# A change to a kernel

A Trainium2 kernel in raw Bass. Each change is traced through the code before it is run; then its result is given, and at the end why.

## The inputs

From the reference program:

~~~python
D_MODEL = 1024
BATCH = 1
SEQ = 512
DEPTH = 2
DEC_BATCH = 8
DEC_SEQ = 8
PAST_LEN = 2048
PAGE_SIZE = 128
N_A = DEPTH // 2
N_B = DEPTH - N_A
CONV_WIDTH = 31
D_FF = 4 * D_MODEL
PLE_DIM = 256
N_HEADS = 8
QK_NOPE = 128
QK_ROPE = 64
V_HEAD = 128
KV_LORA = 512
Q_LORA = 768
ROPE_THETA = 10000.0
Q_BLOCK = 128
EPS = 1e-6
SM_SCALE = (QK_NOPE + QK_ROPE) ** -0.5
kernel_name = 'yoco_conformer_mla_decoder_step'
_drawn_inputs = setup_inputs
def setup_inputs(seed: int = 0) -> dict:
    key = jax.random.key(seed)
    ks = iter(jax.random.split(key, 48))
    def nrm(shape, scale):
        return jax.random.normal(next(ks), shape, jnp.float32) * scale
    def gain(shape):
        return 1.0 + nrm(shape, 0.05)
    n_pages = PAST_LEN // PAGE_SIZE
    n_used = DEC_BATCH * n_pages
    n_phys = n_used + n_used // 4
    page_table = jax.random.permutation(next(ks), n_phys)[:n_used].reshape(DEC_BATCH, n_pages).astype(jnp.int32)
    return {
        'x_prompt': nrm((BATCH, SEQ, D_MODEL), 1.0),
        'x_sample': nrm((DEC_BATCH, DEC_SEQ, D_MODEL), 1.0),
        'state_conv': nrm((N_A, DEC_BATCH, CONV_WIDTH - 1, D_MODEL), 1.0),
        'cache_kv_latent': nrm((n_phys, PAGE_SIZE, KV_LORA), 1.0),
        'cache_k_rope': nrm((n_phys, PAGE_SIZE, QK_ROPE), 1.0),
        'page_table': page_table,
        'p_prompt': nrm((DEPTH, BATCH, SEQ, PLE_DIM), 1.0),
        'p_sample': nrm((DEPTH, DEC_BATCH, DEC_SEQ, PLE_DIM), 1.0),
        'norm_mix_pre': gain((DEPTH, D_MODEL)),
        'norm_mix_post': gain((DEPTH, D_MODEL)),
        'norm_ff_pre': gain((DEPTH, D_MODEL)),
        'norm_ff_post': gain((DEPTH, D_MODEL)),
        'conv_pw1': nrm((N_A, D_MODEL, 2 * D_MODEL), D_MODEL ** -0.5),
        'conv_dw': nrm((N_A, CONV_WIDTH, D_MODEL), CONV_WIDTH ** -0.5),
        'conv_dw_bias': nrm((N_A, D_MODEL), 0.01),
        'conv_ln_g': gain((N_A, D_MODEL)),
        'conv_ln_b': nrm((N_A, D_MODEL), 0.01),
        'conv_pw2': nrm((N_A, D_MODEL, D_MODEL), D_MODEL ** -0.5),
        'kv_in_norm': gain((D_MODEL,)),
        'w_dkv': nrm((D_MODEL, KV_LORA + QK_ROPE), D_MODEL ** -0.5),
        'kv_norm': gain((KV_LORA,)),
        'w_uk': nrm((KV_LORA, N_HEADS, QK_NOPE), KV_LORA ** -0.5),
        'w_uv': nrm((KV_LORA, N_HEADS, V_HEAD), KV_LORA ** -0.5),
        'w_dq': nrm((N_B, D_MODEL, Q_LORA), D_MODEL ** -0.5),
        'q_norm': gain((N_B, Q_LORA)),
        'w_uq': nrm((N_B, Q_LORA, N_HEADS * (QK_NOPE + QK_ROPE)), Q_LORA ** -0.5),
        'w_o': nrm((N_B, N_HEADS * V_HEAD, D_MODEL), (N_HEADS * V_HEAD) ** -0.5),
        'w_up': nrm((DEPTH, D_MODEL, D_FF), D_MODEL ** -0.5),
        'w_down': nrm((DEPTH, D_FF, D_MODEL), D_FF ** -0.5),
        'ple_proj': nrm((DEPTH, PLE_DIM, D_MODEL), PLE_DIM ** -0.5),
        'ple_gate': nrm((DEPTH, D_MODEL, D_MODEL), D_MODEL ** -0.5),
    }
def setup_inputs(seed=0):
    import zlib
    import numpy as np
    out = dict(_drawn_inputs(seed))
    spreads = {}
    factors = {'conv_dw_bias': 2.947, 'conv_ln_b': 6.042}
    for name, (base, spread) in spreads.items():
        noise = np.random.default_rng([zlib.crc32(name.encode()), seed]).standard_normal(out[name].shape)
        drawn = base * np.exp(spread * noise) if base else spread * noise
        out[name] = __import__('jax').numpy.asarray(drawn.astype(out[name].dtype))
    for name, factor in factors.items():
        out[name] = (out[name] * factor).astype(out[name].dtype)
    return out
~~~

## The kernel

This version passes the check below. Parts that the changes do not touch are left out, as marked.

~~~python
from contextlib import ExitStack
import numpy as np
import concourse.bass as bass
from concourse import mybir
F32 = mybir.dt.float32
F32R = mybir.dt.float32r
I32 = mybir.dt.int32
ACT = mybir.ActivationFunctionType
ALU = mybir.AluOpType
AX = mybir.AxisListType
P = 128
D = 1024
KT = D // P
TP, TS = 512, 64
T = TP + TS
H = T // 2
NS, TQ = 8, 8
CW = 31
FF = 4 * D
FC = 4
NCH = FF // P // FC
PLE = 256
NH, DN, DR, DV = 8, 128, 64, 128
CL, QL = 512, 768
PAGES, PAGE = 16, 128
EPS = 1e-6
SCALE = (DN + DR) ** -0.5
NEG = -1e30
RING, WRING = 4, 2
SLOT = 4 * (CL + DR)
WSLOT = 2048
VP = TP + CW - 1
VSQ = TQ + CW - 1
VW = VP + NS * VSQ
class Order:
    def __init__(self, keys):
        self.at = {k: n + 1 for n, k in enumerate(keys)}
    def __call__(self, *key):
        return self.at[key]
# ... lines 40 to 44 left out
PARTS, KIND = [], []
# ... lines 46 to 53 left out
LANDED = [16 * sum(PARTS[g % RING:g + 1:RING]) for g in range(len(PARTS))]
# ... lines 55 to 88 left out
BANKS = 4
# ... lines 90 to 98 left out
def decoder_step(nc, io):
    with ExitStack() as ctx:
        def sb(name, shape, dt=F32):
            return ctx.enter_context(nc.sbuf_tensor(name, shape, dt))
        def sem(name):
            return ctx.enter_context(nc.semaphore(name))
        bank = [ctx.enter_context(nc.psum_tensor(f"bank{i}", [P, 512], F32)) for i in range(8)]
        X = sb("X", [P, KT, T])
        AH, AL = sb("AH", [P, KT, T], F32R), sb("AL", [P, KT, T], F32R)
        BH, BL = sb("BH", [P, FC, T], F32R), sb("BL", [P, FC, T], F32R)
        Y = sb("Y", [P, KT, T])
        RAW = sb("RAW", [P, RING, SLOT])
        WH, WL = sb("WH", [P, WRING, WSLOT], F32R), sb("WL", [P, WRING, WSLOT], F32R)
        R1, R2 = sb("R1", [P, 2, H]), sb("R2", [P, 2, H])
        acc, sq = sb("acc", [P, 2, H]), sb("sq", [P, 2, H])
        scaled, prod = sb("scaled", [P, 2, H]), sb("prod", [P, 2, H])
        root = sb("root", [P, 2, H])
        ident, ones = sb("ident", [P, P]), sb("ones", [P, P])
# ... lines 117 to 120 left out
        S = sb("S", [P, 8064])
        V = S[:, 0:KT * VW].rearrange("p (m c) -> p m c", m=KT)
        v0 = KT * VW
        state_out = S[:, v0:v0 + 1024].rearrange("p (b c) -> p b c", b=2)
        x_stage = S[:, v0:v0 + D]
        taps_stage = RAW[:, 2, 0:D]
        state_stage = RAW[:, 3, 0:2 * D].rearrange("p (g n) -> p g n", g=2)
        yflat = Y[:, :, :].rearrange("p m t -> p (m t)")
        p_stage = S[:, 0:5 * PLE].rearrange("p (b c) -> p b c", b=5)
        QR = S[:, 0:2304].rearrange("p (j t) -> p j t", j=4)
# ... lines 131 to 141 stand in the diff
        vn = root[:, :, :].rearrange("p a b -> p (a b)")[:, 0:TP]
        ukT = acc[:, :, :].rearrange("p a b -> p (a b)")[:, 0:TP]
        PB = [prod[:, :, :].rearrange("p a b -> p (a b)")[:, 0:TP],
              scaled[:, :, :].rearrange("p a b -> p (a b)")[:, 0:TP]]
# ... lines 146 to 152 stand in the diff
        consts, ones_set, vecs, x_in, x_stage_in = sem("consts"), sem("ones_set"), sem("vecs"), sem("x_in"), sem("x_stage_in")
        turned, unturned = sem("turned"), sem("unturned")
        sq_done, acc_done, sum_done, root_done, rstd_done = (sem("sq_done"), sem("acc_done"), sem("sum_done"),
                                                             sem("root_done"), sem("rstd_done"))
        row_step = sem("row_step")
        a_hi, a_lo, x_done, sc_done = sem("a_hi"), sem("a_lo"), sem("x_done"), sem("sc_done")
        xg_done, y_out = sem("xg_done"), [sem("y_out0"), sem("y_out1")]
        out_sem = sem("out_sem")
# ... lines 161 to 166 left out
        conv_step, v_done, gate_sig = sem("conv_step"), sem("v_done"), sem("gate_sig")
# ... lines 168 to 172 left out
        relu_done, sq_relu, u_hi, u_lo = sem("relu_done"), sem("sq_relu"), sem("u_hi"), sem("u_lo")
# ... lines 174 to 180 left out
        def unit_end(phase, h):
            last = {"pw1": 2, "pw2": 2, "dkv": 1, "dq": 2, "uq": 2, "wo": 2, "gate0": 2, "gate1": 2,
# ... lines 183 to 186 left out
        read_before = {"sw": "pw1", "ff0": "pw2", "kv": "gate0", "mx": "dkv", "cq": "dq", "ff1": "wo"}
        gain_of = {"x0": "mix_pre0", "ff0": "ff_pre0", "g0": None, "kv": "kv_in", "mx": "mix_pre1",
                   "cq": "q_norm", "ff1": "ff_pre1", "g1": None, "sw": None}
        tokens = [(b * P, P) for b in range(4)] + [(TP, TS)]
        SLABS = {n: s for n, s, *_ in PHASES}
# ... lines 192 to 198 stand in the diff
                return x_done, XU(*key)
            if st == "sw":
                return sw_val, KT * h + m + 1
            return (ck_val, 4 * h + m + 1) if st == "ck" else (a_lo, A(*key))
        kvt_done, kvt_used = sem("kvt_done"), sem("kvt_used")
        v_mm, v_used, uk_mm, uk_used, ql_mm, ql_used = (sem("v_mm"), sem("v_used"), sem("uk_mm"), sem("uk_used"),
                                                        sem("ql_mm"), sem("ql_used"))
# ... lines 206 to 217 stand in the diff
        block = ctx.enter_context(nc.Block())
        def cache_loads(sp):
            g0 = RAW0["cache"]
            with sp.Fori(0, NS) as i:
                sp.dma_start(table[:], io["page_table"][bass.ds(i, 1), :]).then_inc(table_in, 16)
                sp.wait_ge(table_in, 16)
                sp.sem_clear(table_in)
                for j in range(RING):
                    pages = [sp.value_load(table[0:1, 4 * j + q:4 * j + q + 1], min_val=0,
                                           max_val=io["cache_kv_latent"].shape[0] - 1) for q in range(4)]
                    sp.wait_ge(pe_read_raw, 1 + j + RING * i)
                    sp.wait_ge(ones_set, 1)
# ... lines 230 to 240 stand in the diff
        def _(sp):
            def put(g, parts, dst_slot, i=None, per=0):
                for dst, src in parts:
                    sp.dma_start(dst, src).then_inc(landed[g % RING], 16)
            def slot(g, a, b):
                return RAW[:, g % RING, a:b]
            def cols(w, kt, c0, n):
                return w.rearrange("(k p) n -> p k n", p=P)[:, :, c0:c0 + n] if kt else None
            def free(g, i=0):
                kind, j = KIND[g - RING]
                if kind == "cache":
                    sp.wait_ge(pe_read_raw, 4 + j + 1)
# ... lines 253 to 263 left out
            def mlp(layer, phase):
                up = io["w_up"][layer].rearrange("(k p) (c n) -> p c k n", p=P, n=256)
                down = io["w_down"][layer].rearrange("(c k p) n -> p c k n", p=P, k=FC)
                g0, d0 = RAW0[phase], DENSE0[phase]
# ... lines 268 to 344 left out
            for j in range(6):
# ... lines 346 to 349 left out
                for n, h in enumerate(heads):
                    sp.dma_start(dst[:, :, n * (e1 - e0):(n + 1) * (e1 - e0)], uq[:, :, h, e0:e1])\
                        .then_inc(landed[g % RING], 16)
            for j in range(4):
                g = RAW0["kvh"] + j
                free(g)
                for n, w in enumerate((io["w_uk"], io["w_uv"])):
                    sp.dma_start(slot(g, 1024 * n, 1024 * n + 1024).rearrange("p (k n) -> p k n", k=4),
                                 w.rearrange("(k p) h n -> p k (h n)", p=P)[:, :, 256 * j:256 * j + 256])\
# ... lines 359 to 365 stand in the diff
                free(g)
                sp.dma_start(slot(g, 0, WSLOT).rearrange("p (k n) -> p k n", k=4),
                             io["w_uv"].rearrange("(k p) h n -> p k (h n)", p=P)[:, :, 512 * j:512 * j + 512])\
                    .then_inc(landed[g % RING], 16)
            dense("wo", io["w_o"][0], KT, 256)
            sp.wait_ge(a_lo, A("o", 1, NH - 1))
            load_p(1)
# ... lines 373 to 378 stand in the diff
            g, k, j = dense_slabs[d]
            return 1024 if (k, j) == ("dkv", 2) else floats.get(k, 2048)
        def landed_at(d):
            g = dense_slabs[d][0]
            return landed[g % RING], LANDED[g]
# ... lines 384 to 389 left out
        def _(act):
# ... lines 391 to 468 left out
            for h in range(2):
# ... lines 470 to 473 left out
                for m in range(KT):
# ... lines 475 to 478 left out
                    nc.scalar.activation(prod[:, n % 2, :], scaled[:, SC("sw", h, m) % 2, :], ACT.Sigmoid,
                                         bias=gain("ln_b", m), scale=gain("ln_g", m)).then_inc(sw_sig, 1)
# ... lines 481 to 495 left out
            def mlp(layer):
# ... lines 497 to 517 left out
                for e in range(4):
                    kt, part = e // 2, e % 2
# ... lines 520 to 592 left out
            for hd in range(NH):
# ... lines 594 to 599 left out
                def exp(qb):
# ... lines 601 to 605 left out
                    nc.scalar.activation(PB[n % 2][:, 0:w], bank[4 + n % 2][:, 0:w], ACT.Exp, scale=SCALE,
                                         bias=tiny[:, c + 1:c + 2], accum_out=tiny[:, c + 2:c + 3]).then_inc(s_exp, 1)
# ... lines 608 to 624 left out
                pt(2)
                pt(3)
                act.wait_ge(pv_mm, hd + 1)
# ... lines 628 to 643 stand in the diff
            for hd in range(NH):
                if hd % 4 == 0:
                    hi(DENSE0["uv"] + hd // 4 + 1)
                act.wait_ge(uv_mm, hd + 1)
                nc.scalar.activation(AH[:, hd, TP:T], bank[hd % 4][:, 0:TS], ACT.Copy).then_inc(a_hi, 1)
# ... lines 649 to 667 left out
        def _(pool):
# ... lines 669 to 673 left out
            def add(st, h, m, src, own=True):
# ... lines 675 to 684 left out
                else:
                    pool.wait_ge(acc_done, ACC(st, h, m - 1))
                    nc.gpsimd.tensor_tensor(acc[:, h, :], acc[:, h, :], src, ALU.add).then_inc(acc_done, 1)
            def scale(st, h, m, src):
# ... lines 689 to 693 left out
                    pool.wait_ge(s, v)
                nc.gpsimd.tensor_tensor(scaled[:, SC(st, h, m) % 2, :], src, R2[:, h, :], ALU.mult).then_inc(sc_done, 1)
# ... lines 696 to 703 stand in the diff
                for m in range(KT):
                    add("x0", h, m, None)
            pool.wait_ge(unturned_v, 13)
            pool.wait_ge(unturned_a, 13)
            with pool.Fori(0, 2) as i:
                for j in range(4):
# ... lines 710 to 712 left out
                    nc.gpsimd.tensor_tensor(vm[:, 0, CW - 1:CW - 1 + H], scaled[:, 0, :], prod[:, 0, :], ALU.mult)\
                        .then_inc(v_done, 1)
# ... lines 715 to 788 left out
            nc.gpsimd.tensor_copy(CS[:, :, :], CK[:, :, TP:T]).then_inc(cs_done, 1)
            lo_steps("uq")
            lo_steps("kvh")
            lo_steps("uv")
# ... lines 793 to 806 stand in the diff
            def link(ins):
                steps[0] += 1
                ins.then_inc(dve_step, 1)
                dve.wait_ge(dve_step, steps[0])
# ... lines 811 to 926 left out
            def mlp(layer):
# ... lines 928 to 944 left out
                for e in range(4):
                    kt, part = e // 2, e % 2
# ... lines 947 to 1007 left out
            def rotate(n, t):
                dve.wait_ge(rot_done, n + 1)
                for b, c0, c1 in ((6, 0, TP), (7, TP, T)):
                    nc.vector.tensor_tensor(flat["prod"][:, c0:c1], bank[b][:, 0:c1 - c0], SIN[:, c0:c1], ALU.mult)\
                        .then_inc(rope_step, 1)
                nc.vector.tensor_tensor(t, t, COS, ALU.mult).then_inc(rope_step, 1)
                dve.wait_ge(rope_step, 4 * n + 3)
                nc.vector.tensor_tensor(t, t, flat["prod"][:, 0:T], ALU.add).then_inc(rope_step, 1)
# ... lines 1016 to 1018 left out
            for n, (h, m) in enumerate(pairs + pairs[:8]):
                u = UNIT0["uq"] + n
                dve.wait_ge(unit_done, u + 1)
                dst = half(Y, m, h) if n < 16 else half(QR, m, h)
                nc.vector.tensor_copy(dst, bank[u % BANKS][:, 0:H]).then_inc(bank_free, 1)
# ... lines 1024 to 1032 stand in the diff
                dve.wait_ge(v_mm, hd + 1)
                if hd:
                    dve.wait_ge(pv_mm, hd)
# ... lines 1036 to 1039 left out
                nc.vector.tensor_copy(ukT, bank[2][:, 0:CL]).then_inc(uk_used, 1)
# ... lines 1041 to 1044 left out
                def top(qb):
# ... lines 1046 to 1055 left out
                def norm(qb):
# ... lines 1057 to 1061 left out
                    nc.vector.tensor_scalar(PB[n % 2][:, 0:w], PB[n % 2][:, 0:w], tiny[:, c + 3:c + 4], None,
                                            ALU.mult).then_inc(p_ready, 1)
# ... lines 1064 to 1068 left out
                top(3)
                norm(2)
                norm(3)
                dve.wait_ge(a_hi, A("o", 0, hd))
                nc.vector.tensor_tensor(AL[:, hd, 0:TP], bank[7][:, 0:TP], AH[:, hd, 0:TP].bitcast(F32), ALU.subtract)\
# ... lines 1074 to 1123 stand in the diff
            for hd in range(NH):
                dve.wait_ge(a_hi, A("o", 1, hd))
                nc.vector.tensor_tensor(AL[:, hd, TP:T], bank[hd % 4][:, 0:TS], AH[:, hd, TP:T].bitcast(F32),
                                        ALU.subtract).then_inc(a_lo, 1)
# ... lines 1128 to 1136 left out
        def _(pe):
            def three(out, wsl, hl, first, last, kslices):
                (wh, wl), (xh, xl) = wsl, hl
                nc.tensor.matmul(out, wh, xh, start=first, stop=False)
                nc.tensor.matmul(out, wh, xl, start=False, stop=False)
                return nc.tensor.matmul(out, wl, xh, start=False, stop=last)
# ... lines 1143 to 1198 left out
                    ins = nc.tensor.transpose(dst[:, 0:NG], flat["prod"][0:NG, 0:P], ident[0:NG, 0:NG])
# ... lines 1200 to 1236 left out
            for e, (m, g) in enumerate(STATES):
# ... lines 1238 to 1240 left out
                for q in range(4):
                    if m is None:
                        rows = V[:, 4 * g + q, TP:VP]
                    else:
                        a = VP + (4 * g + q) * VSQ + TQ
                        rows = V[:, m, a:a + CW - 1]
# ... lines 1247 to 1255 left out
            def mlp(layer):
# ... lines 1257 to 1284 left out
                for e in range(4):
                    kt, part = e // 2, e % 2
# ... lines 1287 to 1318 left out
            for j in range(6):
# ... lines 1320 to 1333 left out
                if j < 5:
# ... lines 1335 to 1339 left out
                    for c in range(4):
                        nc.tensor.transpose(bank[4][0:n, c * P:(c + 1) * P], CK[:, c, t0:t0 + n], ident[:, :])
                    nc.tensor.transpose(bank[5][0:n, 0:DR], KR[0:DR, t0:t0 + n], ident[0:DR, 0:DR])\
                        .then_inc(kv_turned, 1)
            pe.wait_ge(bank_free, freed(u - 1))
            for j in range(4):
# ... lines 1346 to 1354 stand in the diff
            for hd in range(NH):
                d = DENSE0["kvh"] + hd // 2
                slot = RAW[:, (RAW0["kvh"] + hd // 2) % RING]
# ... lines 1358 to 1392 left out
                def scores(qb):
                    n, w = 4 * hd + qb, (qb + 1) * P
                    if n >= 2:
                        pe.wait_ge(s_exp, n - 1)
                    r0 = DR * (hd % 2)
                    q = slice(qb * P, (qb + 1) * P)
                    dst = bank[4 + n % 2][:, 0:w]
                    nc.tensor.matmul(dst, Y[:, hd, q], kT[:, 0:w], start=True, stop=False)
                    nc.tensor.matmul(dst, QR[r0:r0 + DR, hd // 2, q], KR[r0:r0 + DR, 0:w], start=False, stop=True)\
                        .then_inc(s_mm, 1)
                def turn(qb):
                    n = 4 * hd + qb
                    pe.wait_ge(p_ready, n + 1)
                    if n:
                        pe.wait_ge(pt_used, n)
                    for k in range(qb + 1):
                        ins = nc.tensor.transpose(bank[6][:, k * P:(k + 1) * P], PB[n % 2][:, k * P:(k + 1) * P],
                                                  ident[:, :])
                    ins.then_inc(pt_mm, 1)
# ... lines 1412 to 1426 left out
                                           start=k == 0, stop=k == 3)
                ins.then_inc(pv_mm, 1)
# ... lines 1429 to 1490 stand in the diff
                if hd % 4 == 0:
                    slab_ready(d)
# ... lines 1493 to 1521 left out
_OUTS = [("y_prompt", (1, TP, D)), ("y_sample", (NS, TQ, D)), ("new_conv_prompt", (1, 1, CW - 1, D)),
         ("new_conv_sample", (1, NS, CW - 1, D)), ("new_kv_prompt", (1, TP, CL)), ("new_kr_prompt", (1, TP, DR)),
         ("new_kv_sample", (NS, TQ, CL)), ("new_kr_sample", (NS, TQ, DR))]
def shape_constants():
# ... lines 1526 to 1533 stand in the diff
    ang = (pos[None, :] * freqs.astype(np.float32)[:, None]).astype(np.float32)
    c[:, 320:320 + T] = np.tile(np.cos(ang), (P // hd, 1))
    c[:, 896:896 + T] = np.tile(np.sin(ang), (P // hd, 1))
# ... lines 1537 to 1541 left out
def kernel(**inputs):
# ... lines 1543 to 1545 left out
    arrays, io = {}, {}
    for name in _INS:
        a = np.ascontiguousarray(inputs[name])
        arrays[f"in_{name}"] = a
        io[name] = nc.dram_tensor(f"in_{name}", a.shape, mybir.dt.from_np(a.dtype), kind="ExternalInput").ap()
    arrays["in_consts"] = shape_constants()
    io["consts"] = nc.dram_tensor("in_consts", (P, 1600), F32, kind="ExternalInput").ap()
    for name, shape in _OUTS:
        io[name] = nc.dram_tensor(f"out_{name}", shape, F32, kind="ExternalOutput").ap()
# ... lines 1555 to 1557 left out
~~~

## The check

Each version is built for the chip and then run in the instruction-level simulator with its race detector on. The run must end, and the outputs must be finite and agree with the reference within bounds. A version can fail by a data race, a semaphore race, a deadlock, NaN or inf, wrong values, a read of memory that it has not written, or a refusal by the build. The simulator fills memory that was never written with NaN and refuses most reads of bytes that still belong to an earlier tile. The race detector takes semaphore waits and drains, with what follows from them, as order. Queue order serves between TensorE's matmuls and transposes, except in the row-tile case below; on another engine it does not order a compute instruction's write after an earlier compute instruction's read, whatever the distance. It also counts as data races, when nothing orders them, two engines on one PSUM bank and 32-partition quadrant, reads included; two matmuls from different row tiles of one tiling mode into one bank and quadrant; and two Pool instructions in which different Q7 cores both read or both write the same 16 partitions, the cores being counted from each operand's start partition. A wait on an engine's compute instruction covers its earlier compute instructions. Most reads of SBUF or PSUM bytes last written under another tensor's name are refused, padding included.

## Change 1, to the kernel above

~~~diff
--- before.py
+++ after.py
@@ -131,11 +131,11 @@
         KR = S[:, 2304:2880]
         QLAT = S[:, 2880:4928].rearrange("p (c q) -> p c q", c=4)
         CS = S[:, 4928:5184].rearrange("p (c t) -> p c t", c=4)
-        QRS = S[0:DR, 5184:5696]
+        QRS = S[:, 5184:5696]
         CK = S[:, 5696:8000].rearrange("p (c t) -> p c t", c=4)
         PT = S[:, 5696:7744].rearrange("p (k q) -> p k q", k=4)
-        KTS = S[:, 5696:6976].rearrange("p (b c) -> p b c", b=2)
-        PS = S[:, 6976:8064].rearrange("p (k q) -> p k q", k=17)
+        SPT = S[:, 5696:5952].rearrange("p (k q) -> p k q", k=4)
+        OUT, OUTN = S[0:64, 5952:6464], S[0:64, 6464:6976]
         COS, SIN, ROT = S[:, 2880:3456], S[:, 3456:4032], S[:, 4032:4160]
         kv_stage = S[:, 4160:4736]
         kT = sq[:, :, :].rearrange("p a b -> p (a b)")[:, 0:TP]
@@ -146,7 +146,7 @@
         flat = {n: t[:, :, :].rearrange("p a b -> p (a b)") for n, t in
                 (("prod", prod), ("scaled", scaled), ("sq", sq), ("root", root), ("acc", acc))}
         cmask = R2[:, :, :].rearrange("p a b -> p (a b)")[:, 0:P]
-        nmask = R2[:, :, :].rearrange("p a b -> p (a b)")[0:TQ, P:P + 64]
+        nmask = R2[:, :, :].rearrange("p a b -> p (a b)")[0:64, P:P + TQ]
         landed = [sem(f"landed{i}") for i in range(RING)]
         hi_done, lo_done, w_used, pe_read_raw = sem("hi_done"), sem("lo_done"), sem("w_used"), sem("pe_read_raw")
         unit_done, bank_free = sem("unit_done"), sem("bank_free")
@@ -192,7 +192,9 @@
         KR_STEP = 7
         STATES = [(m, g) for m in range(KT) for g in range(2)] + [(None, 0), (None, 1)]
         NORM_OF = {"sw": "lv"}
-        SM = 13
+        SM = Order([("mask",), ("new_top",)] + [(w, j) for j in range(4) for w in ("top", "bias", "sum", "out")]
+                   + [("recip",), ("scale",)])
+        NSM = len(SM.at)
         def scaled_read(key):
             st, h, m = key
             if st in ("y0", "m0", "y1", "m1"):
@@ -206,12 +208,13 @@
         s_mm, s_masked, s_max, s_exp, s_rec, p_ready = (sem("s_mm"), sem("s_masked"), sem("s_max"), sem("s_exp"),
                                                         sem("s_rec"), sem("p_ready"))
         pt_mm, pt_used, pv_mm = sem("pt_mm"), sem("pt_used"), sem("pv_mm")
-        table_in, page_mm, page_c, page_r, qk_mm, new_in, new_nat, new_nat_c = (
-            sem("table_in"), sem("page_mm"), sem("page_c"), sem("page_r"), sem("qk_mm"), sem("new_in"),
-            sem("new_nat"), sem("new_nat_c"))
-        sm_step, max_t, max_b, den_b, prob, out_mm, lat_out = (sem("sm_step"), sem("max_t"), sem("max_b"),
-                                                               sem("den_b"), sem("prob"), sem("out_mm"), sem("lat_out"))
-        new_mm, dve_step = sem("new_mm"), sem("dve_step")
+        table_in, page_mm, key_hi, key_lo, score_mm, new_in, q_hi, q_lo = (
+            sem("table_in"), sem("page_mm"), sem("key_hi"), sem("key_lo"), sem("score_mm"), sem("new_in"), sem("q_hi"),
+            sem("q_lo"))
+        new_mm, new_nat, new_nat_c, sm_step, exp_done, spt_mm, spt_c, out_mm, lat_out = (
+            sem("new_mm"), sem("new_nat"), sem("new_nat_c"), sem("sm_step"), sem("exp_done"), sem("spt_mm"),
+            sem("spt_c"), sem("out_mm"), sem("lat_out"))
+        dve_step, dup_set, seen = sem("dve_step"), sem("dup_set"), sem("seen")
         qrs_mm, qrs_c, uv_mm, y_turned, y_copied_v, y_copied_a = (sem("qrs_mm"), sem("qrs_c"), sem("uv_mm"),
                                                                   sem("y_turned"), sem("y_copied_v"), sem("y_copied_a"))
         table = sb("table", [1, PAGES], I32)
@@ -230,11 +233,12 @@
                     if j == 0:
                         sp.wait_ge(lo_done, DENSE0["kvh"] + 4)
                     for q in range(4):
-                        dst = RAW[:, (g0 + j) % RING, 576 * q:576 * q + 576].rearrange("p (a c) -> p a c", a=1)
-                        sp.dma_start(dst[:, :, 0:CL],
+                        dst = RAW[:, (g0 + j) % RING].rearrange("p (a c) -> p a c", a=1)
+                        sp.dma_start(dst[:, :, q * CL:(q + 1) * CL],
                                      io["cache_kv_latent"].rearrange("n p c -> p n c")[:, bass.ds(pages[q], 1)])\
                             .then_inc(landed[(g0 + j) % RING], 16)
-                        sp.dma_start(dst[:, :, CL:CL + DR],
+                        r = 4 * CL + DR * (q // 2 + 2 * (q % 2))
+                        sp.dma_start(dst[:, :, r:r + DR],
                                      io["cache_k_rope"].rearrange("n p c -> p n c")[:, bass.ds(pages[q], 1)])\
                             .then_inc(landed[(g0 + j) % RING], 16)
         @block.sync
@@ -359,7 +363,7 @@
                         .then_inc(landed[g % RING], 16)
             sp.wait_ge(sc_done, SC("cq", 1, 5))
             sp.dma_start(cmask, io["consts"][:, 128:256]).then_inc(consts, 16)
-            sp.dma_start(nmask, io["consts"][0:TQ, 256:320]).then_inc(consts, 16)
+            sp.dma_start(nmask, io["consts"][0:64, 256:264]).then_inc(consts, 16)
             cache_loads(sp)
             for j in range(2):
                 g = RAW0["uv"] + j
@@ -373,6 +377,18 @@
             mlp(1, "mlp1")
             ple(1, "ple1")
             dense("gate1", io["ple_gate"][1], KT, 256)
+        scratch = flat["acc"]
+        NK, NKR = scratch[:, 0:32].rearrange("p (c t) -> p c t", c=4), scratch[0:DR, 32:40]
+        SN, PN = scratch[0:64, 64:72], scratch[0:64, 72:80]
+        TOP, NM, ALPHA, PSUMS, SUMQ = (scratch[0:64, 80 + 8 * k:88 + 8 * k] for k in range(5))
+        QS = flat["prod"][:, 0:256].rearrange("p (c q) -> p c q", c=4)
+        QSR = flat["prod"][:, 256:320]
+        NEWC, NPT = flat["sq"][0:TQ, 0:CL], flat["root"][0:TQ, 0:64]
+        SP = flat["scaled"][0:64, 0:512]
+        rope_bank = bank[3][:, 0:256].rearrange("p (a b) -> p a b", a=4)
+        DUP = flat["sq"][:, 0:256].rearrange("p (e c) -> p e c", e=2)
+        def col(t, j):
+            return t[:, j:j + 1]
         dense_slabs = [(g, k, j) for g, (k, j) in enumerate(KIND) if k != "cache"]
         floats = {"ple0": 2048, "ple1": 2048, "uq": 1536}
         def slab_size(d):
@@ -628,16 +644,55 @@
                 if hd == 0:
                     act.wait_ge(unit_done, unit_end("uq", 1))
                 nc.scalar.activation(AH[:, hd, 0:TP], bank[7][:, 0:TP], ACT.Copy).then_inc(a_hi, 1)
-            with act.Fori(0, NS) as i:
-                for kt in range(16):
-                    act.wait_ge(page_mm, kt + 1 + 16 * i)
-                    act.wait_ge(qk_mm, kt + 1 + 16 * i)
-                    nc.scalar.activation(KTS[:, kt % 2, 0:CL], bank[4 + kt % 2][:, 0:CL], ACT.Copy).then_inc(page_c, 1)
-                act.wait_ge(new_nat, 1 + i)
-                nc.scalar.activation(flat["sq"][0:TQ, 0:CL], bank[3][0:TQ, 0:CL], ACT.Copy).then_inc(new_nat_c, 1)
-                act.wait_ge(sm_step, 11 + SM * i)
-                nc.scalar.activation(PS[:, 0:16, :], PS[:, 0:16, :], ACT.Exp, scale=SCALE).then_inc(prob, 1)
-                nc.scalar.activation(PS[0:TQ, 16, :], PS[0:TQ, 16, :], ACT.Exp, scale=SCALE).then_inc(prob, 1)
+            def key(c, n):
+                act.wait_ge(page_mm, c + 1 + 5 * n)
+                if c == 0:
+                    act.wait_ge(score_mm, n + 1)
+                dst, src = (BH[:, c, 0:TP], bank[4 + c][:, 0:TP]) if c < 4 else (BH[:, :, TP:T], rope_bank)
+                nc.scalar.activation(dst, src, ACT.Copy).then_inc(key_hi, 1)
+            def queries(i):
+                act.wait_ge(new_in, 4 + 4 * i)
+                act.wait_ge(score_mm, 1 + 4 * i)
+                nc.scalar.activation(AH[:, 0:4, TP:T], QS, ACT.Copy).then_inc(q_hi, 1)
+                nc.scalar.activation(AH[:, 4, TP:T], QSR, ACT.Copy).then_inc(q_hi, 1)
+            def new_values(i):
+                act.wait_ge(new_nat, 2 + i)
+                nc.scalar.activation(NEWC, bank[4][0:TQ, 0:CL], ACT.Copy).then_inc(new_nat_c, 1)
+            def slab(j, i, last):
+                act.wait_ge(sm_step, SM("bias", j) + NSM * i)
+                nc.scalar.activation(SP, bank[0][0:64, :], ACT.Exp, scale=SCALE, bias=col(NM, j), accum_out=col(PSUMS, j))\
+                    .then_inc(exp_done, 1)
+                if j == 0:
+                    nc.scalar.activation(PN, SN, ACT.Exp, scale=SCALE, bias=col(NM, 0), accum_out=col(PSUMS, 4))\
+                        .then_inc(exp_done, 1)
+                else:
+                    nc.scalar.activation(col(ALPHA, j), col(NM, j - 1), ACT.Exp, scale=-1.0, bias=col(NM, j))\
+                        .then_inc(exp_done, 1)
+                if not last:
+                    for c in range(3):
+                        key(c, j + 1 + 4 * i)
+                act.wait_ge(spt_mm, j + 1 + 4 * i)
+                act.wait_ge(pe_read_raw, 4 + j + 4 * i)
+                nc.scalar.activation(SPT, bank[1][:, 0:256].rearrange("p (k q) -> p k q", k=4), ACT.Copy)\
+                    .then_inc(spt_c, 1)
+                if j == 0:
+                    nc.scalar.activation(NPT, bank[1][0:TQ, 256:320], ACT.Copy).then_inc(spt_c, 1)
+                if not last:
+                    for c in range(3, 5):
+                        key(c, j + 1 + 4 * i)
+            def sequence(i, last):
+                for j in range(4):
+                    slab(j, i, last and j == 3)
+                if not last:
+                    queries(i + 1)
+                    new_values(i + 1)
+            queries(0)
+            for c in range(5):
+                key(c, 0)
+            new_values(0)
+            with act.Fori(0, NS - 1) as i:
+                sequence(i, False)
+            sequence(NS - 1, True)
             act.wait_ge(lat_out, 1 + NS)
             hi(DENSE0["uv"])
             nc.scalar.activation(BH[:, :, 0:TP], QLAT[:, :, :], ACT.Copy).then_inc(b_hi, 1)
@@ -696,8 +751,8 @@
             nc.gpsimd.memset(ones[:], 1.0).then_inc(ones_set, 1)
             nc.gpsimd.memset(eps[:], EPS).then_inc(ones_set, 1)
             nc.gpsimd.memset(V[:, :, 0:CW - 1], 0.0).then_inc(ones_set, 1)
-            for s, n in ((bank_free, BANKS), (w_used, WRING), (v_done, 3), (u_lo, 2), (qk_mm, 2), (page_c, 2),
-                         (page_r, 2), (lat_out, 1)):
+            for s, n in ((bank_free, BANKS), (w_used, WRING), (v_done, 3), (u_lo, 2), (key_lo, 5), (score_mm, 1), (new_nat, 1),
+                         (lat_out, 1)):
                 pool.sem_inc(s, n)
             lo(0)
             for h in range(2):
@@ -793,14 +848,6 @@
             lo_steps("wo")
             after_mixer("y1", "x3")
             mlp(1)
-        scratch = flat["acc"]
-        NK, NKR = scratch[:, 0:32].rearrange("p (c t) -> p c t", c=4), scratch[0:DR, 32:40]
-        MX0, MX1, MB = scratch[:, 64:128], scratch[:, 128:192], scratch[:, 192:256]
-        LS, LI, SN = scratch[:, 256:320], scratch[:, 320:384], scratch[0:TQ, 384:448]
-        MROW, DIAG = scratch[0:64, 448:449], scratch[0:64, 450:514]
-        QS = flat["prod"][:, 0:256].rearrange("p (c q) -> p c q", c=4)
-        QSR = flat["prod"][0:DR, 256:320]
-        NEWC = flat["sq"][0:TQ, 0:CL]
         @block.vector
         def _(dve):
             steps = [0]
@@ -1024,9 +1071,12 @@
             dve.wait_ge(bank_free, freed(UNIT0["uq"] + 23))
             for j in range(4):
                 rotate(1 + j, QR[:, j, :])
+            for e in range(2):
+                for r in range(2):
+                    nc.vector.tensor_copy(DUP[:, e, DR * r:DR * r + DR], ident[:, DR * e:DR * e + DR]).then_inc(dup_set, 1)
             dve.wait_ge(qrs_mm, 1)
             nc.vector.tensor_copy(QRS.rearrange("p (s h t) -> p h s t", s=NS, h=NH),
-                                  bank[5][0:DR, 0:512].rearrange("p (h s t) -> p h s t", s=NS, h=NH)).then_inc(qrs_c, 1)
+                                  bank[5][:, 0:512].rearrange("p (h s t) -> p h s t", s=NS, h=NH)).then_inc(qrs_c, 1)
             dve.wait_ge(consts, 48)
             dve.wait_ge(kv_out, 32 * 5)
             for hd in range(NH):
@@ -1074,50 +1124,76 @@
                     .then_inc(a_lo, 1)
             dve.wait_ge(cs_done, 1)
             dve.wait_ge(ql_used, NH)
-            with dve.Fori(0, NS) as i:
-                dve.wait_ge(lat_out, 1 + i)
+            def gather(i):
+                dve.wait_ge(new_nat, i + 1)
                 nc.vector.tensor_copy(NK, CS[:, :, bass.ds(TQ * i, TQ)]).then_inc(new_in, 1)
                 nc.vector.tensor_copy(NKR, KR[0:DR, bass.ds(TP + TQ * i, TQ)]).then_inc(new_in, 1)
                 nc.vector.tensor_copy(QS, QLAT[:, :, bass.ds(64 * i, 64)]).then_inc(new_in, 1)
                 nc.vector.tensor_copy(QSR, QRS[:, bass.ds(64 * i, 64)]).then_inc(new_in, 1)
-                for kt in range(16):
-                    dve.wait_ge(page_mm, kt + 1 + 16 * i)
-                    dve.wait_ge(qk_mm, kt + 1 + 16 * i)
-                    nc.vector.tensor_copy(KTS[0:DR, kt % 2, CL:CL + P], bank[6 + kt % 2][0:DR, 0:P]).then_inc(page_r, 1)
-                def step(n, ins):
-                    ins.then_inc(sm_step, 1)
+            def queries(i):
+                dve.wait_ge(q_hi, 2 + 2 * i)
+                nc.vector.tensor_tensor(AL[:, 0:4, TP:T], QS, AH[:, 0:4, TP:T].bitcast(F32), ALU.subtract)\
+                    .then_inc(q_lo, 1)
+                nc.vector.tensor_tensor(AL[:, 4, TP:T], QSR, AH[:, 4, TP:T].bitcast(F32), ALU.subtract)\
+                    .then_inc(q_lo, 1)
+            def key(c, n):
+                dve.wait_ge(key_hi, c + 1 + 5 * n)
+                dst, part, src = (BL[:, c, 0:TP], BH[:, c, 0:TP], bank[4 + c][:, 0:TP]) if c < 4 else \
+                    (BL[:, :, TP:T], BH[:, :, TP:T], rope_bank)
+                nc.vector.tensor_tensor(dst, src, part.bitcast(F32), ALU.subtract).then_inc(key_lo, 1)
+            def step(ins):
+                ins.then_inc(sm_step, 1)
+            def new_top(i):
                 dve.wait_ge(new_mm, 1 + i)
-                step(1, nc.vector.tensor_tensor(SN, bank[2][0:TQ, 0:64], nmask, ALU.add))
-                dve.wait_ge(qk_mm, 16 + 2 + 16 * i)
-                for b, mx in ((0, MX0), (1, MX1)):
-                    step(2 + b, nc.vector.tensor_reduce(mx, bank[b][:, 0:512].rearrange("p (k q) -> p q k", q=64), AX.X,
-                                                        ALU.max))
-                dve.wait_ge(sm_step, 3 + SM * i)
-                step(4, nc.vector.tensor_tensor(MX0, MX0, MX1, ALU.max))
-                dve.wait_ge(sm_step, 4 + SM * i)
-                step(5, nc.vector.tensor_tensor(MX0[0:TQ], MX0[0:TQ], SN, ALU.max))
-                dve.wait_ge(max_t, 1 + i)
-                step(6, nc.vector.tensor_reduce(MROW, bank[6][0:64, 0:P], AX.X, ALU.max))
-                dve.wait_ge(sm_step, 6 + SM * i)
-                step(7, nc.vector.tensor_scalar(DIAG, ident[0:64, 0:64], MROW, None, ALU.mult))
-                dve.wait_ge(max_b, 1 + i)
-                step(8, nc.vector.tensor_copy(MB, bank[7][:, 0:64]))
-                dve.wait_ge(sm_step, 8 + SM * i)
-                for b in range(2):
-                    step(9 + b, nc.vector.tensor_tensor(
-                        PS[:, 8 * b:8 * b + 8, :], bank[b][:, 0:512].rearrange("p (k q) -> p k q", q=64),
-                        MB.rearrange("p (a q) -> p a q", a=1).to_broadcast([P, 8, 64]), ALU.subtract))
-                step(11, nc.vector.tensor_tensor(PS[0:TQ, 16, :], SN, MB[0:TQ], ALU.subtract))
-                dve.wait_ge(prob, 2 + 2 * i)
-                step(12, nc.vector.tensor_reduce(LS, PS[:, 0:16, :].rearrange("p k q -> p q k"), AX.X, ALU.add))
-                dve.wait_ge(den_b, 1 + i)
-                step(13, nc.vector.reciprocal(LI, bank[6][:, 0:64]))
-                dve.wait_ge(sm_step, 13 + SM * i)
+                step(nc.vector.tensor_tensor(SN, bank[3][0:64, 256:264], nmask, ALU.add))
+                dve.wait_ge(sm_step, SM("mask") + NSM * i)
+                step(nc.vector.tensor_reduce(col(TOP, 4), SN, AX.X, ALU.max))
+            def slab(j, i, last):
+                if j == 3 and not last:
+                    gather(i + 1)
+                dve.wait_ge(score_mm, j + 2 + 4 * i)
+                step(nc.vector.tensor_reduce(col(TOP, j), bank[0][0:64, :], AX.X, ALU.max))
+                dve.wait_ge(sm_step, SM("top", j) + NSM * i)
+                if j == 0:
+                    step(nc.vector.tensor_scalar(col(NM, 0), col(TOP, 0), col(TOP, 4), -SCALE, ALU.max, ALU.mult))
+                else:
+                    step(nc.vector.tensor_scalar(col(NM, j), col(TOP, j), -SCALE, col(NM, j - 1), ALU.mult, ALU.min))
+                if not last:
+                    for c in range(5):
+                        key(c, j + 1 + 4 * i)
+                    if j == 3:
+                        queries(i + 1)
+                dve.wait_ge(exp_done, 2 * j + 2 + 8 * i)
+                if j == 0:
+                    step(nc.vector.tensor_tensor(col(SUMQ, 0), col(PSUMS, 0), col(PSUMS, 4), ALU.add))
+                    dve.wait_ge(pe_read_raw, 5 + j + 4 * i)
+                    step(nc.vector.tensor_copy(OUT, bank[2][0:64, :]))
+                else:
+                    step(nc.vector.tensor_scalar(col(SUMQ, j), col(SUMQ, j - 1), col(ALPHA, j), col(PSUMS, j),
+                                                 ALU.mult, ALU.add))
+                    dve.wait_ge(pe_read_raw, 5 + j + 4 * i)
+                    dve.wait_ge(sm_step, SM("sum", j) + NSM * i)
+                    step(nc.vector.scalar_tensor_tensor(out=OUT, in0=OUT, scalar=col(ALPHA, j), in1=bank[2][0:64, :],
+                                                        op0=ALU.mult, op1=ALU.add))
+            def sequence(i, last):
+                for j in range(4):
+                    slab(j, i, last and j == 3)
+                step(nc.vector.reciprocal(col(SUMQ, 4), col(SUMQ, 3)))
+                dve.wait_ge(sm_step, SM("recip") + NSM * i)
+                step(nc.vector.tensor_scalar(OUTN, OUT, col(SUMQ, 4), None, ALU.mult))
+                if not last:
+                    new_top(i + 1)
                 dve.wait_ge(out_mm, 1 + i)
-                nc.vector.tensor_tensor(QLAT[:, :, bass.ds(64 * i, 64)],
-                                        bank[3][:, 0:256].rearrange("p (c q) -> p c q", c=4),
-                                        LI.rearrange("p (a q) -> p a q", a=1).to_broadcast([P, 4, 64]), ALU.mult)\
-                    .then_inc(lat_out, 1)
+                nc.vector.tensor_copy(QLAT[:, :, bass.ds(64 * i, 64)],
+                                      bank[6][:, 0:256].rearrange("p (c q) -> p c q", c=4)).then_inc(lat_out, 1)
+            gather(0)
+            queries(0)
+            for c in range(5):
+                key(c, 0)
+            new_top(0)
+            with dve.Fori(0, NS - 1) as i:
+                sequence(i, False)
+            sequence(NS - 1, True)
             dve.wait_ge(b_hi, 9)
             nc.vector.tensor_tensor(BL[:, :, 0:TP], QLAT[:, :, :], BH[:, :, 0:TP].bitcast(F32), ALU.subtract)\
                 .then_inc(b_lo, 1)
@@ -1346,9 +1422,10 @@
                 rot(1 + j, QR[:, j, :])
             pe.wait_ge(rope_step, 20)
             pe.wait_ge(kv_staged, 10)
+            pe.wait_ge(dup_set, 4)
             for h in range(NH):
                 e = h % 2
-                ins = nc.tensor.matmul(bank[5][0:DR, h * TS:(h + 1) * TS], ident[:, e * DR:(e + 1) * DR],
+                ins = nc.tensor.matmul(bank[5][:, h * TS:(h + 1) * TS], DUP[:, e, :],
                                        QR[:, h // 2, TP:T], start=True, stop=True)
             ins.then_inc(qrs_mm, 1)
             pe.wait_ge(qrs_c, 1)
@@ -1429,62 +1506,96 @@
             pe.wait_ge(a_lo, A("o", 0, NH - 1))
             pe.wait_ge(ql_used, NH)
             g0 = RAW0["cache"]
-            with pe.Fori(0, NS) as i:
-                pe.wait_ge(lat_out, 1 + i)
-                def page(kt):
-                    j, q = kt // 4, kt % 4
-                    if q == 0:
-                        pe.wait_ge(landed[(g0 + j) % RING], LANDED[g0 + j] + 128 * i)
-                    pe.wait_ge(page_c, kt + 1 + 16 * i)
-                    pe.wait_ge(page_r, kt + 1 + 16 * i)
-                    src = RAW[:, (g0 + j) % RING, q * 576:(q + 1) * 576]
-                    for c in range(4):
-                        nc.tensor.transpose(bank[4 + kt % 2][:, c * P:(c + 1) * P], src[:, c * P:(c + 1) * P], ident[:, :])
-                    nc.tensor.transpose(bank[6 + kt % 2][0:DR, 0:P], src[:, CL:CL + DR], ident[:, :]).then_inc(page_mm, 1)
-                def score(kt):
-                    pe.wait_ge(page_c, kt + 3 + 16 * i)
-                    pe.wait_ge(page_r, kt + 3 + 16 * i)
-                    dst = bank[kt // 8][:, (kt % 8) * 64:(kt % 8 + 1) * 64]
-                    for c in range(4):
-                        nc.tensor.matmul(dst, KTS[:, kt % 2, c * P:(c + 1) * P], QS[:, c, :],
-                                         start=c == 0, stop=False)
-                    nc.tensor.matmul(dst, KTS[0:DR, kt % 2, CL:CL + P], QSR, start=False,
-                                     stop=True).then_inc(qk_mm, 1)
-                page(0)
+            def page_slab(j, c):
+                src = RAW[:, (g0 + j) % RING]
+                if c < 4:
+                    for q in range(4):
+                        ins = nc.tensor.transpose(bank[4 + c][:, q * P:(q + 1) * P],
+                                                  src[:, q * CL + c * P:q * CL + (c + 1) * P], ident[:, :])
+                else:
+                    for q in range(2):
+                        a = 4 * CL + q * P
+                        ins = nc.tensor.transpose(bank[3][:, q * P:(q + 1) * P], src[:, a:a + P], ident[:, :])
+                ins.then_inc(page_mm, 1)
+            def keys(j, i, cs):
+                if 0 in cs:
+                    pe.wait_ge(landed[(g0 + j) % RING], LANDED[g0 + j] + 128 * i)
+                for c in cs:
+                    pe.wait_ge(key_lo, c + 1 + 5 * j + 20 * i)
+                    if j == 0 and c == 2:
+                        pe.wait_ge(lat_out, 1 + i)
+                    if j == 1 and c == 0:
+                        pe.wait_ge(new_nat_c, 1 + i)
+                    page_slab(j, c)
+            def new_keys(i):
                 pe.wait_ge(new_in, 4 + 4 * i)
-                for kt in range(16):
-                    if kt < 15:
-                        page(kt + 1)
-                    score(kt)
+                pe.wait_ge(key_lo, 10 + 20 * i)
+                dst = bank[3][0:64, 256:264]
                 for c in range(4):
-                    nc.tensor.matmul(bank[2][0:TQ, 0:64], NK[:, c, :], QS[:, c, :], start=c == 0,
-                                     stop=False)
-                nc.tensor.matmul(bank[2][0:TQ, 0:64], NKR, QSR, start=False, stop=True)\
-                    .then_inc(new_mm, 1)
+                    nc.tensor.matmul(dst, QS[:, c, :], NK[:, c, :], start=c == 0, stop=False)
+                nc.tensor.matmul(dst, QSR[0:DR], NKR, start=False, stop=True).then_inc(new_mm, 1)
                 for c in range(4):
-                    ins = nc.tensor.transpose(bank[3][0:TQ, c * P:(c + 1) * P], NK[:, c, :], ident[:, :])
+                    ins = nc.tensor.transpose(bank[4][0:TQ, c * P:(c + 1) * P], NK[:, c, :], ident[:, :])
                 ins.then_inc(new_nat, 1)
-                pe.wait_ge(sm_step, 5 + SM * i)
-                nc.tensor.transpose(bank[6][:, 0:P], scratch[:, 64:192], ident[:, :]).then_inc(max_t, 1)
-                pe.wait_ge(sm_step, 7 + SM * i)
-                nc.tensor.matmul(bank[7][:, 0:64], ones[0:64, :], DIAG, start=True, stop=True).then_inc(max_b, 1)
-                pe.wait_ge(prob, 2 + 2 * i)
-                pe.wait_ge(new_nat_c, 1 + i)
+            def scores(j, i):
+                pe.wait_ge(key_lo, 10 + 5 * j + 20 * i)
+                if j == 0:
+                    pe.wait_ge(q_lo, 2 + 2 * i)
                 for c in range(4):
-                    dst = bank[3][:, c * 64:(c + 1) * 64]
-                    nc.tensor.matmul(dst, NEWC[:, c * P:(c + 1) * P], PS[0:TQ, 16, :], start=True, stop=False)
-                    for kt in range(16):
-                        src = RAW[:, (g0 + kt // 4) % RING, (kt % 4) * 576:(kt % 4 + 1) * 576]
-                        ins = nc.tensor.matmul(dst, src[:, c * P:(c + 1) * P], PS[:, kt, :], start=False, stop=kt == 15)
-                        if c == 3 and kt % 4 == 3 and kt < 15:
-                            ins.then_inc(pe_read_raw, 1)
+                    three(bank[0][0:64, 0:512], (AH[:, c, TP:T], AL[:, c, TP:T]), (BH[:, c, 0:TP], BL[:, c, 0:TP]),
+                          c == 0, False, None)
+                for r in range(2):
+                    rows = slice(DR * r, DR * r + DR)
+                    ins = three(bank[0][0:64, 256 * r:256 * r + 256].rearrange("p (a b) -> p a b", a=4),
+                                (AH[rows, 4, TP:T], AL[rows, 4, TP:T]), (BH[rows, :, TP:T], BL[rows, :, TP:T]),
+                                False, r == 1, None)
+                ins.then_inc(score_mm, 1)
+            def turn(j, i):
+                pe.wait_ge(exp_done, (2 if j == 0 else 2 * j + 1) + 8 * i)
+                pe.sem_inc(seen, 1)
+                for k in range(4):
+                    ins = nc.tensor.transpose(bank[1][:, k * 64:(k + 1) * 64], SP[:, k * P:(k + 1) * P],
+                                              ident[0:64, 0:64])
+                if j == 0:
+                    ins = nc.tensor.transpose(bank[1][0:TQ, 256:320], PN, ident[0:64, 0:64])
+                ins.then_inc(spt_mm, 1)
+            def values(j, i):
+                pe.wait_ge(spt_c, (j + 2 if j else 2) + 5 * i)
+                dst = bank[2][0:64, 0:512]
+                if j == 0:
+                    pe.wait_ge(new_nat_c, 1 + i)
+                    pe.wait_ge(sm_step, SM("new_top") + NSM * i)
+                    nc.tensor.matmul(dst, NPT, NEWC, start=True, stop=False)
+                else:
+                    pe.wait_ge(sm_step, SM("out", j - 1) + NSM * i)
+                src = RAW[:, (g0 + j) % RING]
+                for k in range(4):
+                    ins = nc.tensor.matmul(dst, SPT[:, k, :], src[:, k * CL:(k + 1) * CL], start=j > 0 and k == 0,
+                                           stop=k == 3)
+                ins.then_inc(pe_read_raw, 1)
+            def sequence(i, last):
+                for j in range(4):
+                    scores(j, i)
+                    nj, ni = (j + 1, i) if j < 3 else (0, i + 1)
+                    if not (last and j == 3):
+                        keys(nj, ni, range(3))
+                    turn(j, i)
+                    if not (last and j == 3):
+                        keys(nj, ni, range(3, 5))
+                    values(j, i)
+                if not last:
+                    new_keys(i + 1)
+                pe.wait_ge(sm_step, SM("scale") + NSM * i)
+                pe.sem_inc(seen, 1)
+                for c in range(4):
+                    ins = nc.tensor.transpose(bank[6][:, c * 64:(c + 1) * 64], OUTN[:, c * P:(c + 1) * P],
+                                              ident[0:64, 0:64])
                 ins.then_inc(out_mm, 1)
-                pe.wait_ge(sm_step, 12 + SM * i)
-                nc.tensor.matmul(bank[6][:, 0:64], ones[:, :], LS, start=True, stop=False)
-                nc.tensor.matmul(bank[6][:, 0:64], ones[0:TQ, :], PS[0:TQ, 16, :], start=False, stop=True)\
-                    .then_inc(den_b, 1)
-                pe.wait_ge(out_mm, 1 + i)
-                pe.sem_inc(pe_read_raw, 1)
+            keys(0, 0, range(5))
+            new_keys(0)
+            with pe.Fori(0, NS - 1) as i:
+                sequence(i, False)
+            sequence(NS - 1, True)
             pe.wait_ge(b_lo, 9)
             for hd in range(NH):
                 d = DENSE0["uv"] + hd // 4
@@ -1526,8 +1637,8 @@
     c = np.zeros((P, 1600), np.float32)
     c[:, 0:P] = np.eye(P)
     c[:, P:2 * P] = np.where(np.arange(P)[None, :] <= np.arange(P)[:, None], 0.0, NEG)
-    new = np.where(np.arange(TQ)[:, None] <= np.arange(TQ)[None, :], 0.0, NEG)
-    c[0:TQ, 256:320] = np.tile(new, (1, NH))
+    new = np.where(np.arange(TQ)[None, :] <= np.arange(TQ)[:, None], 0.0, NEG)
+    c[0:64, 256:264] = np.tile(new, (NH, 1))
     hd = DR // 2
     freqs = (np.float32(1.0) / np.float32(10000.0) ** (np.arange(hd, dtype=np.float32) / np.float32(hd)))
     pos = np.concatenate([np.arange(TP), np.tile(PAGES * PAGE + np.arange(TQ), NS)]).astype(np.float32)
~~~

### Trace

1. Hunks in order.
 - Views of `S`: `QRS` widens to 128 partitions. `KTS` and `PS` go. `SPT` (5696:5952), `OUT` (5952:6464) and `OUTN` (6464:6976) come.
 - `nmask` becomes [64, 8].
 - `SM` becomes an `Order` of 20 keys.
 - Semaphores `key_hi`, `key_lo`, `score_mm`, `q_hi`, `q_lo`, `exp_done`, `spt_mm`, `spt_c`, `dup_set`, `seen` are added.
 - Cache DMAs: four latents at 0:2048, ropes at 2048:2304.
 - `nmask` DMA and new scratch views over `acc`, `prod`, `sq`, `root`, `scaled`.
 - ACT: `key`, `queries`, `new_values`, `slab`, `sequence`.
 - Pool: initial increments `key_lo` 5, `score_mm` 1, `new_nat` 1, `lat_out` 1.
 - DVE: `DUP`, 128-row `QRS`, `gather`, `queries`, `key`, `new_top`, `slab`, `sequence`.
 - PE: `DUP` matmuls, `keys`, `new_keys`, `scores`, `turn`, `values`, `sequence`; banks 0 to 7.
 - Constants: mask transposed and tiled over heads.

2. Does the page layout fit and match? A slot has 4*(512+64) = 2304 floats. Ropes start at `r = 4 * CL + DR * (q // 2 + 2 * (q % 2))`: pages 0, 1, 2, 3 land at 2048, 2176, 2112, 2240. Transposing 2048:2176 puts page 0 on rows 0-63 and page 2 on rows 64-127. The second transpose does the same for pages 1 and 3. In `scores`, r=0 fills columns 0:256 (pages 0, 1) and r=1 fills 256:512 (pages 2, 3). This agrees with latent columns `q * P`. `SPT` ends where `OUT` starts, and `OUTN` ends at 6976, below 8064.

3. Mask: row h*8+t, column s, zero for s <= t. `QS` columns are h*8+t within the sequence, so the orientation is right. `DUP[:, e, :]` holds two copies of the 64 identity columns, so both halves of `QRS` receive the same query. Four `dup_set` increments meet `pe.wait_ge(dup_set, 4)`.

4. Key pipeline, slab n = 4i+j. PE waits `key_lo >= c + 1 + 5 * j + 20 * i`. With 5 given at the start, n=0 needs 1 to 5 and passes; n=1, c=0 needs 6, which is one real increment, the reading of slab 0 chunk 0. ACT `key(0, n)` waits `score_mm >= n + 1`: 1 given, so n score groups have finished reading `BH`. DVE follows `key_hi`, hence the same order protects `BL`. `scores(0, 0)` needs `key_lo >= 10`, five real increments. These counts are consistent.

5. Softmax counts. Per sequence `exp_done` gains 8, `spt_c` 5, `sm_step` 2+16+2 = 20. For j=0, `turn` waits 2; for j=3, it waits 7, the first exp of slab 3. `values` waits `spt_c` 2, 3, 4, 5. `pe_read_raw` starts at 4: DVE waits 5 after values 0 and 8 after values 3. ACT waits 4+j before rewriting `SPT`, after the preceding values. No disagreement.

6. Bank 0 in `scores`: `rows = slice(DR * r, DR * r + DR)`. The r=0 trio reads partitions 0-63 and the r=1 trio reads 64-127, both writing partitions 0:64 of bank 0, with no wait between. Are these two row tiles of one mode? The Trainium skill's PSUM page states that different row tiles may not write one bank together, and the tensor page lets the row group follow the operands' start partition. That makes the pair a real suspicion. The PSUM page also notes that float32r matmuls force a full col_grp; the Trainium skill does not say what row mode a 64-row float32r matmul takes, and no printed line names one. It stays open as a possible data race.

7. Bank 3: `new_keys(i)` writes columns 256:264 after `key_lo >= 10 + 20 * i`, so every rope read of slab 4i is over. The next rope write is `keys(1, i, range(3, 5))`, issued after `turn(0, i)`. That turn waits on exps which follow DVE's `bias` of slab 0, itself after `new_top(i)`. Closed by `pe.wait_ge(exp_done, ...)`.

8. Bank 4: `new_keys(i)` writes it after slab 4i was read. The next writer is `keys(1, i, ...)`, c=0, held by `pe.wait_ge(new_nat_c, 1 + i)`. On the first trip ACT runs `new_values(0)` on `new_nat >= 2`: one given, one from `new_keys(0)`. Met.

9. Bank 6 is shared by key chunk 2 and the output transposes. The guard is `if j == 0 and c == 2: pe.wait_ge(lat_out, 1 + i)`. For `keys(0, 0, range(5))` it needs 1, and Pool gave 1: it passes. Who raises it further? Only DVE's `QLAT` copy at the end of `sequence(i)`, behind `dve.wait_ge(out_mm, 1 + i)`.

10. Run PE's `sequence(0, False)`. Trips j=0, 1, 2 call `keys(1, 0)`, `keys(2, 0)`, `keys(3, 0)`, none with j == 0, so no `lat_out` wait. Trip j=3: `nj, ni = (0, 1)`, then `keys(0, 1, range(3))`. Inside it c=0 needs `key_lo` 21 and c=1 needs 22, both supplied by slab 3's reads. At c=2 PE waits `lat_out >= 1 + 1 = 2`. Its value is 1.

11. Can DVE raise it to 2 by then? The first DVE increment needs `out_mm >= 1`. `out_mm` receives no initial value and is raised only by PE's `ins.then_inc(out_mm, 1)` at the end of the same `sequence(0)`, after `turn(3, 0)`, `values(3, 0)` and `new_keys(1)`. All of those stand behind the wait in PE's queue. DVE is also held earlier: in its slab 3 it needs `key(2, 4)`, hence `page_mm` 23, which PE has not issued. The wait cannot be met.

12. Could an omitted line add another to `lat_out`? ACT ends with `act.wait_ge(lat_out, 1 + NS)` = 9, which equals one given plus eight sequences. The printed Pool list gives 1. An extra hidden increment would let the `uv` work start before sequence 7's copy, so the printed total is consistent with one.

13. Does bank 6 need that wait there? At `keys(0, i+1)` the outputs of sequence i have not been written. They come later, behind DVE's `scale` step, which follows its read of slab 4(i+1). The next chunk-2 write after them is `keys(1, i+1, ...)`. The printed guard therefore asks one slab too early for an event that its own queue must still produce.

14. Ranking. Step 10's cycle holds on every schedule: PE waits for `lat_out` 2, DVE waits first for page chunk 2 of slab 4 and would then wait for `out_mm`, ACT waits for `page_mm` 23, and SP can refill no further. The row-tile pair of step 6 comes earlier in time, at `scores(0, 0)`, but depends on how the 64-row float32r matmuls are tiled. The forecast is a hang in the first sequence, with a reported data race as the main alternative.

Verdict before the run: it deadlocks (chance of passing: 3 in 100).

### Result

The version failed with a data race.

~~~text
PsumBankConflict: PSUM bank conflict (core 0): PE WRITE(bank0) and the earlier PE WRITE(bank0) both use PSUM bank 0, partitions 0-31, and nothing orders them: the earlier instruction is PE instruction #6634 and engine PE is only synchronized with PE instructions through #6610. PSUM collision: two Tensor Engine matmuls from different row tiles (stationary operands at SBUF partitions 0 and 64, tiling mode 64x128) write the same PSUM bank quadrant (partitions 0-63 and 0-63) without ordering. The PE array runs different row tiles of one tiling mode concurrently; on trn2 this is NRT error 1004 (PSUM_COLLISION) at 4 or more fp32 columns per matmul and silently wrong sums at 1-2 columns.
Prior Instruction I-13626 :  PE Matmult out=[dt.float32@bank0_set:[[512, 64], [1, 256]]] in=[dt.float32r@BH_set+512:[[2304, 64], [576, 4], [1, 64]], dt.float32r@AL_set+2816:[[4608, 64], [1, 64]]] start_tensor_calc=False stop_tensor_calc=False tile_size=(64, 64) tile_position=(0, 0) 
Current Instruction I-13627 :  PE Matmult out=[dt.float32@bank0_set+256:[[512, 64], [1, 256]]] in=[dt.float32r@BH_set+147968:[[2304, 64], [576, 4], [1, 64]], dt.float32r@AH_set+297728:[[4608, 64], [1, 64]]] start_tensor_calc=False stop_tensor_calc=False tile_size=(64, 64) tile_position=(64, 0) 
~~~

## Why change 1 failed

Another version passed the same check. Against the failing version:

~~~diff
--- before.py
+++ after.py
@@ -214,7 +214,7 @@
         new_mm, new_nat, new_nat_c, sm_step, exp_done, spt_mm, spt_c, out_mm, lat_out = (
             sem("new_mm"), sem("new_nat"), sem("new_nat_c"), sem("sm_step"), sem("exp_done"), sem("spt_mm"),
             sem("spt_c"), sem("out_mm"), sem("lat_out"))
-        dve_step, dup_set, seen = sem("dve_step"), sem("dup_set"), sem("seen")
+        dve_step, dup_set, seen, qsr_zero = sem("dve_step"), sem("dup_set"), sem("seen"), sem("qsr_zero")
         qrs_mm, qrs_c, uv_mm, y_turned, y_copied_v, y_copied_a = (sem("qrs_mm"), sem("qrs_c"), sem("uv_mm"),
                                                                   sem("y_turned"), sem("y_copied_v"), sem("y_copied_a"))
         table = sb("table", [1, PAGES], I32)
@@ -382,7 +382,7 @@
         SN, PN = scratch[0:64, 64:72], scratch[0:64, 72:80]
         TOP, NM, ALPHA, PSUMS, SUMQ = (scratch[0:64, 80 + 8 * k:88 + 8 * k] for k in range(5))
         QS = flat["prod"][:, 0:256].rearrange("p (c q) -> p c q", c=4)
-        QSR = flat["prod"][:, 256:320]
+        QSR = flat["prod"][:, 256:384].rearrange("p (r q) -> p r q", r=2)
         NEWC, NPT = flat["sq"][0:TQ, 0:CL], flat["root"][0:TQ, 0:64]
         SP = flat["scaled"][0:64, 0:512]
         rope_bank = bank[3][:, 0:256].rearrange("p (a b) -> p a b", a=4)
@@ -651,10 +651,10 @@
                 dst, src = (BH[:, c, 0:TP], bank[4 + c][:, 0:TP]) if c < 4 else (BH[:, :, TP:T], rope_bank)
                 nc.scalar.activation(dst, src, ACT.Copy).then_inc(key_hi, 1)
             def queries(i):
-                act.wait_ge(new_in, 4 + 4 * i)
+                act.wait_ge(new_in, 5 + 5 * i)
                 act.wait_ge(score_mm, 1 + 4 * i)
                 nc.scalar.activation(AH[:, 0:4, TP:T], QS, ACT.Copy).then_inc(q_hi, 1)
-                nc.scalar.activation(AH[:, 4, TP:T], QSR, ACT.Copy).then_inc(q_hi, 1)
+                nc.scalar.activation(AH[:, 4:6, TP:T], QSR, ACT.Copy).then_inc(q_hi, 1)
             def new_values(i):
                 act.wait_ge(new_nat, 2 + i)
                 nc.scalar.activation(NEWC, bank[4][0:TQ, 0:CL], ACT.Copy).then_inc(new_nat_c, 1)
@@ -1129,12 +1129,14 @@
                 nc.vector.tensor_copy(NK, CS[:, :, bass.ds(TQ * i, TQ)]).then_inc(new_in, 1)
                 nc.vector.tensor_copy(NKR, KR[0:DR, bass.ds(TP + TQ * i, TQ)]).then_inc(new_in, 1)
                 nc.vector.tensor_copy(QS, QLAT[:, :, bass.ds(64 * i, 64)]).then_inc(new_in, 1)
-                nc.vector.tensor_copy(QSR, QRS[:, bass.ds(64 * i, 64)]).then_inc(new_in, 1)
+                for r in range(2):
+                    rows = slice(DR * r, DR * r + DR)
+                    nc.vector.tensor_copy(QSR[rows, r, :], QRS[rows, bass.ds(64 * i, 64)]).then_inc(new_in, 1)
             def queries(i):
                 dve.wait_ge(q_hi, 2 + 2 * i)
                 nc.vector.tensor_tensor(AL[:, 0:4, TP:T], QS, AH[:, 0:4, TP:T].bitcast(F32), ALU.subtract)\
                     .then_inc(q_lo, 1)
-                nc.vector.tensor_tensor(AL[:, 4, TP:T], QSR, AH[:, 4, TP:T].bitcast(F32), ALU.subtract)\
+                nc.vector.tensor_tensor(AL[:, 4:6, TP:T], QSR, AH[:, 4:6, TP:T].bitcast(F32), ALU.subtract)\
                     .then_inc(q_lo, 1)
             def key(c, n):
                 dve.wait_ge(key_hi, c + 1 + 5 * n)
@@ -1186,6 +1188,8 @@
                 dve.wait_ge(out_mm, 1 + i)
                 nc.vector.tensor_copy(QLAT[:, :, bass.ds(64 * i, 64)],
                                       bank[6][:, 0:256].rearrange("p (c q) -> p c q", c=4)).then_inc(lat_out, 1)
+            nc.vector.memset(QSR, 0.0).then_inc(qsr_zero, 1)
+            dve.wait_ge(qsr_zero, 1)
             gather(0)
             queries(0)
             for c in range(5):
@@ -1522,18 +1526,18 @@
                     pe.wait_ge(landed[(g0 + j) % RING], LANDED[g0 + j] + 128 * i)
                 for c in cs:
                     pe.wait_ge(key_lo, c + 1 + 5 * j + 20 * i)
-                    if j == 0 and c == 2:
+                    if j == 1 and c == 2:
                         pe.wait_ge(lat_out, 1 + i)
                     if j == 1 and c == 0:
                         pe.wait_ge(new_nat_c, 1 + i)
                     page_slab(j, c)
             def new_keys(i):
-                pe.wait_ge(new_in, 4 + 4 * i)
+                pe.wait_ge(new_in, 5 + 5 * i)
                 pe.wait_ge(key_lo, 10 + 20 * i)
                 dst = bank[3][0:64, 256:264]
                 for c in range(4):
                     nc.tensor.matmul(dst, QS[:, c, :], NK[:, c, :], start=c == 0, stop=False)
-                nc.tensor.matmul(dst, QSR[0:DR], NKR, start=False, stop=True).then_inc(new_mm, 1)
+                nc.tensor.matmul(dst, QSR[0:DR, 0, :], NKR, start=False, stop=True).then_inc(new_mm, 1)
                 for c in range(4):
                     ins = nc.tensor.transpose(bank[4][0:TQ, c * P:(c + 1) * P], NK[:, c, :], ident[:, :])
                 ins.then_inc(new_nat, 1)
@@ -1545,9 +1549,8 @@
                     three(bank[0][0:64, 0:512], (AH[:, c, TP:T], AL[:, c, TP:T]), (BH[:, c, 0:TP], BL[:, c, 0:TP]),
                           c == 0, False, None)
                 for r in range(2):
-                    rows = slice(DR * r, DR * r + DR)
                     ins = three(bank[0][0:64, 256 * r:256 * r + 256].rearrange("p (a b) -> p a b", a=4),
-                                (AH[rows, 4, TP:T], AL[rows, 4, TP:T]), (BH[rows, :, TP:T], BL[rows, :, TP:T]),
+                                (AH[:, 4 + r, TP:T], AL[:, 4 + r, TP:T]), (BH[:, :, TP:T], BL[:, :, TP:T]),
                                 False, r == 1, None)
                 ins.then_inc(score_mm, 1)
             def turn(j, i):
~~~

In `scores`, `rows = slice(DR * r, DR * r + DR)` slices both operands of the rope products. For r=0 they start at SBUF partition 0, for r=1 at partition 64, each with 64 rows. The message gives tile positions (0, 0) and (64, 0), both with `tile_size=(64, 64)`. The last r=0 product (`AL`, I-13626) and the first r=1 product (`AH`, I-13627) write columns 0:256 and 256:512 of `bank[0][0:64]`, with no wait between. Disjoint columns do not help.

The deciding rule stands in the check's text and in the message: queue order does not serve across row tiles of one tiling mode in one bank and quadrant. The Trainium skill's PSUM page states the same hazard.

The repair gives `QSR` two slices. The memset and the half-row copies leave `QSR[:, r, :]` zero outside its own 64 rows, the new counts and `AH[:, 4:6, TP:T]` carry both, and `AH[:, 4 + r, TP:T]` against `BH[:, :, TP:T]` contracts 128 rows. Zero rows cancel the other pages, and no second row tile remains: a cure.

A chip would be harmed: the PSUM page measured error 1004 at 4 or more fp32 columns, and each product here writes 256.

The trace in hindsight. Step 6 found the exact pair but left it open: "The Trainium skill does not say what row mode a 64-row float32r matmul takes". The remark on col_grp concerns columns. The tensor page ties the row position to the operands' start partition, and both trios have the same 64-row, 64-column weights, so one mode with positions 0 and 64 followed from `rows`. Step 14 then called the pair dependent on tiling and ranked it below the hang, although it also noted that `scores(0, 0)` comes first.

The hang of steps 10 and 11 recounts correctly: `keys(0, 1, range(3))` needs `lat_out` 2, with 1 given and the next increment behind `out_mm` in the same PE queue. It is not run, as the race stopped the version first. The passing version does not have it: `if j == 1 and c == 2:` waits inside sequence i for 1 + i, which the given 1 and the i earlier copies supply.

To carry over. When a TensorE contraction is split into partition halves, compare the operands' start partitions and the output's bank and quadrant: different row tiles of one tiling mode that write one bank and quadrant race, even for disjoint columns, unless a wait or an explicit drain stands between them. Rank a certain early collision above a later hang.
